# A change to a kernel

A Trainium2 kernel in raw Bass for eight cores. Each change is traced through the code before it is run; then its result is given, and at the end why.

## The inputs

From the reference program:

~~~python
D_MODEL = 1024
BATCH = 4
SEQ = 8192
DEPTH = 1
DEC_BATCH = 16
DEC_SEQ = 64
PAST_LEN = 1024
CHUNK = 64
POOL_WINDOWS = (2, 4, 8, 16)
N_POOL_GROUPS = len(POOL_WINDOWS)
POOL_WIDTH = D_MODEL // 2
POOL_GROUP_DIM = POOL_WIDTH // N_POOL_GROUPS
POOL_HIST = max(POOL_WINDOWS) - 1
GMLP_CHUNK = 128
N_GMLP_HEADS = 4
GMLP_WIDTH = D_MODEL - POOL_WIDTH
GMLP_HEAD_DIM = GMLP_WIDTH // N_GMLP_HEADS
MIX_WIDTH = POOL_WIDTH + GMLP_WIDTH
IN_WIDTH = POOL_WIDTH + 2 * GMLP_WIDTH
D_FF = 4 * D_MODEL
EPS = 1e-6
kernel_name = "hymba_pool_gmlp_stream_step"
def setup_inputs(seed: int = 0) -> dict:
    key = jax.random.key(seed)
    ks = jax.random.split(key, 16)
    f32 = jnp.float32
    nrm = lambda k, s, sc: jax.random.normal(k, s, f32) * sc
    return {
        "x_prompt": nrm(ks[0], (BATCH, SEQ, D_MODEL), 1.0),
        "x_sample": nrm(ks[1], (DEC_BATCH, DEC_SEQ, D_MODEL), 1.0),
        "state_pool": nrm(ks[2], (DEPTH, DEC_BATCH, POOL_HIST, POOL_WIDTH), 1.0),
        "norm1_g": 1.0 + nrm(ks[3], (DEPTH, D_MODEL), 0.02),
        "w_in": nrm(ks[4], (DEPTH, D_MODEL, IN_WIDTH), D_MODEL ** -0.5),
        "pool_w": nrm(ks[5], (DEPTH, N_POOL_GROUPS, POOL_GROUP_DIM, POOL_GROUP_DIM), POOL_GROUP_DIM ** -0.5),
        "pool_scale": 1.0 + nrm(ks[6], (DEPTH, POOL_WIDTH), 0.1),
        "gmlp_ws": nrm(ks[7], (DEPTH, N_GMLP_HEADS, GMLP_CHUNK, GMLP_CHUNK), GMLP_CHUNK ** -0.5),
        "gmlp_b": 1.0 + nrm(ks[8], (DEPTH, N_GMLP_HEADS, GMLP_CHUNK), 0.1),
        "w_out": nrm(ks[9], (DEPTH, MIX_WIDTH, D_MODEL), MIX_WIDTH ** -0.5),
        "norm2_g": 1.0 + nrm(ks[10], (DEPTH, D_MODEL), 0.02),
        "w_up": nrm(ks[11], (DEPTH, D_MODEL, D_FF), D_MODEL ** -0.5),
        "w_down": nrm(ks[12], (DEPTH, D_FF, D_MODEL), D_FF ** -0.5),
        "normf_g": 1.0 + nrm(ks[13], (D_MODEL,), 0.02),
    }
~~~

## The kernel

This version passes the check below. Parts that the changes do not touch are left out, as marked.

~~~python
import contextlib
import numpy as np
import concourse.bass as bass
import concourse.mybir as mybir
from concourse.bass_utils import run_bass_kernel_spmd
F32 = mybir.dt.float32
BF16 = mybir.dt.bfloat16
I32 = mybir.dt.int32
AF = mybir.ActivationFunctionType
ALU = mybir.AluOpType
NCORES = 8
D = 1024
NT = 3
TOK = NT * 128
TB = [0, 3, 6, 10, 14, 18, 22, 26, 30, 33]
UB = [0, 3] + list(range(6, 33, 2)) + [33]
NS, NU, NB = len(TB) - 1, len(UB) - 1, TB[-1]
LAST, LASTU, LASTB = NS - 1, NU - 1, NB - 1
AW = 16 + TOK
NRING = 5
NXB = 10
NHB = 3
NSTG = 2
EPS = 1e-6
RSQRT_MAGIC = 0x5f3759df
PORD = (3, 6, 2, 1, 5, 7, 4)
USES = {1: ((0, 0, 1), (1, 1, 1)), 2: ((1, 0, 1), (1, 1, -1)), 3: ((0, 1, 1), (1, 1, 1)), 4: ((0, 0, 1), (1, 0, 1)),
        5: ((0, 0, 1), (0, 1, -1)), 6: ((1, 1, 1),), 7: ((0, 0, 1),)}
COMBOS = ((3, (1, 0), (1, 1), 1), (6, (0, 0), (1, 0), 1), (1, (0, 0), (1, 1), -1), (7, (0, 1), (1, 1), 1), (4, (0, 1), (0, 0), 1))
UPO = (0, 2, 4, 6, 1, 3, 5, 7)
POOL_W = (2, 4, 8, 16)
C_INV, C_PSC, C_HIST, NCONST = 0, 64, 68, 196
def unit_of(t):
    return max(u for u in range(NU) if UB[u] <= t)
def tile_of(t):
    return max(j for j in range(NS) if TB[j] <= t)
def units_of(j):
    return [u for u in range(NU) if tile_of(UB[u]) == j]
def wide(u):
    return (UB[u + 1] - UB[u]) * 128
def chunks(u):
    return (4, 2) if wide(u) == 256 else (2, 4)
def squared(t):
    return tile_of(t) < 2 or tile_of(t) == LAST
class Sig:
    def __init__(self, name, step=1):
        self.name, self.step, self.n, self.sem, self.at = name, step, 0, None, {}
    def hit(self, *key):
        self.n += self.step
        self.at[key] = self.n
        return self.sem, self.step
class Eng:
    def __init__(self, e):
        self.e, self.seen = e, {}
    def wait_ge(self, sig, *key):
        if self.e is None:
            return
        v = sig.at[key]
        if self.seen.get(sig.name, 0) < v:
            self.e.wait_ge(sig.sem, v)
            self.seen[sig.name] = v
class Count:
    def op(self, *a, **k):
        return self
    matmul = transpose = activation = tensor_tensor = tensor_scalar = op
    scalar_tensor_tensor = tensor_copy = reciprocal = memset = op
    dma_start = then_inc = op
def opening():
    s = [("fill", 8, None), ("g1b", 0), ("g1b", 1),
         ("sq1", 0), ("fill", 6, ("x", 0)), ("fill", 2, ("sq", 0)), ("va1", 0), ("sr1", 0), ("rc1", 0), ("ap1", 0),
         ("fill", 3, ("rs", 0)),
         ("sq1", 2), ("va1", 2), ("trp1", 0), ("sq1", 1), ("va1", 1), ("sr1", 2), ("rc1", 2), ("ap1", 2), ("sqh",),
         ("sr1", 1), ("rc1", 1), ("ap1", 1), ("fill", 6, ("sq", 2)), ("vh", 0, 0, 0), ("fill", 5, ("rs", 2)),
         ("trp1", 2), ("sq1", 4), ("fill", 2, ("rs", 1)), ("trp1", 1), ("chh",), ("cc1", 4), ("ap1", 4), ("aph",),
         ("sq1", 3), ("vh", 0, 2, 0), ("vh", 0, 1, 0), ("wi", 0, 2), ("trp1", 4), ("wi", 0, 3), ("halot",),
         ("vh", 1, 1, 0), ("halom",), ("cc1", 3), ("ap1", 3), ("wi", 0, 0), ("trp1", 3), ("pl", 0, 0), ("wi", 0, 1),
         ("sq1", 5), ("cc1", 5), ("ap1", 5),
         ("vh", 1, 1, 1), ("vh", 1, 0, 0), ("vh", 0, 0, 1), ("vh", 1, 0, 1), ("vh", 0, 1, 1), ("vh", 0, 2, 1),
         ("pl", 0, 1), ("wi", 0, 4), ("trp1", 5), ("wi", 0, 5), ("pl", 0, 2), ("wi", 0, 6), ("vh", 1, 2, 0), ("pl", 0, 3), ("ah", 0),
         ("pw",), ("vh", 1, 2, 1), ("wi", 0, 7), ("wi", 1, 4), ("wi", 1, 5), ("wi", 1, 0), ("gm", 0, 0), ("mx", 0, 0), ("wi", 1, 1),
         ("gm", 0, 1), ("mx", 0, 1), ("wi", 1, 2), ("gm", 0, 2), ("mx", 0, 2), ("wi", 1, 3), ("gm", 0, 3), ("mx", 0, 3)]
    s += [("fold", 0, g) for g in range(4)] + [("pl", 1, 0)] + [("fold", 1, g) for g in range(4)]
    s += [("rl", 4), ("pl", 1, 1), ("wo", 0, 0, 0), ("wo", 0, 0, 1), ("ap2", 0), ("sq2", 0), ("wo", 0, 1, 0),
          ("wo", 0, 1, 1), ("va2", 0), ("ap2", 1), ("sq2", 1), ("wo", 0, 2, 0), ("va2", 1), ("trp2", 0),
          ("wo", 0, 2, 1), ("ap2", 2), ("sq2", 2), ("pl", 1, 2), ("wi", 1, 6), ("trp2", 1), ("wi", 1, 7), ("pl", 1, 3), ("ah", 1),
          ("va2", 2), ("trp2", 2), ("gm", 1, 0), ("mx", 1, 0),
          ("pup", 0, 0, 0, 0), ("gm", 1, 1), ("mx", 1, 1), ("pup", 0, 0, 0, 1), ("gm", 1, 2), ("mx", 1, 2),
          ("pup", 0, 0, 0, 2), ("gm", 1, 3), ("mx", 1, 3), ("pup", 0, 0, 0, 3), ("pup", 0, 0, 1, 0), ("pup", 0, 0, 1, 1), ("wo", 1, 0, 0),
          ("wo", 1, 0, 1), ("ap2", 3), ("sq2", 3), ("wo", 1, 1, 0),
          ("va2", 3), ("wo", 1, 1, 1), ("ap2", 4), ("sq2", 4), ("trp2", 3), ("wo", 1, 2, 0), ("va2", 4), ("wo", 1, 2, 1), ("ap2", 5),
          ("sq2", 5), ("trp2", 4), ("va2", 5), ("pup", 0, 0, 1, 2), ("trp2", 5),
          ("pup", 0, 0, 1, 3)]
    s += [("st", q) for q in range(4)]
    return s
def weave(steps, into):
    return [x for k, st in enumerate(steps) for x in [st] + into.get(k, [])]
def front(u):
    nb, t0 = UB[u + 1] - UB[u], UB[u]
    f = [[("v", u, n)] for n in range(nb)] + ([[("vc",)]] if u == LASTU else [])
    f += [[("wi", u, 0), ("wi", u, 1)], [("wi", u, 2), ("pl", u, 0), ("wi", u, 3)], [("pl", u, 1), ("wi", u, 4), ("wi", u, 5)],
          [("wi", u, 6), ("wi", u, 7), ("pl", u, 2)], [("pl", u, 3), ("ah", u)] + ([("so",)] if u == LASTU else []),
          [("gm", u, k) for k in range(4)] + [("mx", u, 0)], [("mx", u, 1), ("mx", u, 2)], [("mx", u, 3)]]
    w = []
    for n in range(nb):
        w += [[("wo", u, n, 0), ("wo", u, n, 1)] + ([("ap2", t0 + n)] if squared(t0) else []) + [("sq2", t0 + n)]]
    return f, w
def norm2(u):
    ts = range(UB[u], UB[u + 1])
    return [("va2", t) for t in ts] if squared(UB[u]) else [("ch2", u)] + [("ap2", t) for t in ts]
def xconv(u, c0, c1):
    return [[("xt", u, c), ("xc", u, c)] for c in range(c0, c1)]
def put(into, at, *lists):
    for k, x in enumerate(lists):
        into.setdefault(at + k, []).extend(x)
def pair_mid():
    s = []
    for c in range(4):
        for h in range(2):
            q = 4 * c + h
            s += [("pup", i, c, h, m) for i in range(2) for m in range(4) if (i, c) != (0, 0)] + [("rl", q + 5), ("st", q + 4)]
        for hh in range(2):
            q = 4 * c + 2 + hh
# ... lines 123 to 125 left out
    for i in range(2):
        for hh in range(2):
            s += [("pdn", i, 3, hh, n) for n in range(NT)]
            if i == 1:
                s += [("rl", 19 + hh)]
    at = {st: k for k, st in enumerate(s)}
    into = {}
    for c in range(4):
        downs = [st for st in s if st[0] == "pdn" and st[2] == c]
        for i in range(5):
            put(into, at[downs[2 * i + (3 if c == 0 else 1)]], [("bc", c, i), ("bs", c, i)])
    a = at[("pup", 1, 0, 0, 0)]
    put(into, a, [("xt", 2, 0), ("xt", 2, 1)])
    a = at[("pdn", 0, 0, 0, 0)]
    put(into, a, [("sq1", 6)], [("sq1", 7)], [("xc", 2, 0), ("xt", 2, 2)], [("xc", 2, 1), ("xt", 2, 3)], [("ch1", 2), ("sq1", 8)], [("dg", 2), ("sq1", 9)])
    a = at[("pdn", 0, 0, 1, 0)]
    put(into, a, [], [("ch1", 3)], [("xc", 2, 2), ("xt", 3, 0)], [], [("xc", 2, 3), ("xt", 3, 1)])
    put(into, at[("pup", 0, 1, 0, 1)], [], [], [], [("dg", 3)])
    spots = [k for k, st in enumerate(s) if st[0] in ("pup", "pdn")]
    k0 = spots.index(at[("pup", 0, 1, 0, 1)])
    for u in (2, 3):
        f, w = front(u)
        for part in f:
            put(into, spots[k0], part)
            k0 += 1
        put(into, spots[k0 - len(f) + 1], [("rb", u)])
        for c, k in enumerate((0, 1, 9, 10)):
            put(into, spots[k0 + k], [("xc", u + 1, c)] + ([("xt", u + 1, c + 2)] if c < 2 else []))
        if u == 3:
            put(into, spots[k0 - len(f)], [("xt", 4, 0), ("xt", 4, 1)])
        k0 += 4
        for part in w:
            put(into, spots[k0], part)
            k0 += 1
        put(into, spots[k0], [("ch2", u)])
        put(into, spots[k0 + 1], [("ap2", UB[u])])
        if u == 2:
            put(into, spots[k0 + 2], [("ap2", 7)])
        k0 += 8
    put(into, at[("pdn", 0, 3, 0, 0)], [("trp2", 6), ("ap2", 9)], [("trp2", 7)], [("trp2", 8)])
    put(into, at[("pdn", 0, 3, 1, 0)], [("trp2", 9)])
    put(into, at[("pdn", 0, 3, 1, 2)], [("sqf", 0), ("sqf", 1), ("sqf", 2), ("chf", 0)])
    put(into, at[("pdn", 1, 3, 0, 0)], [("apf", 0), ("ys", 0)], [("apf", 1), ("ys", 1)], [("apf", 2), ("ys", 2)],
        [("xl", 10), ("xl", 11), ("xl", 12)])
    return weave(s, into)
def period(j):
# ... lines 172 to 182 left out
    if j < LAST:
        tn = [t for t in range(TB[j + 1] + 2, TB[j + 2]) if t > 12]
        un = units_of(j + 1)
        put(into, 8, [("xl", t) for t in tn])
        for u, at in ((un[0], 17 if j == 2 else 8), (un[1], 26)):
            ts = range(UB[u], UB[u + 1])
            put(into, at, *[[("sq1", t)] for t in ts])
            put(into, at + 2, [("ch1", u)], [("dg", u)])
        put(into, 22 if j == 2 else 15, [("rb", un[0])])
        for c in range(4 if j > 2 else 0):
# ... lines 193 to 238 left out
NLOADS = 16 + 22 * 6 + 16
def build_nc():
    nc = bass.Bass("TRN2", target_bir_lowering=False, dynamic_dma_scratch_size=8192)
    def din(name, shape, dt=F32):
        return nc.dram_tensor(name, list(shape), dt, kind="ExternalInput").ap()
    def dout(name, shape, dt=F32):
        return nc.dram_tensor(name, list(shape), dt, kind="ExternalOutput").ap()
# ... lines 246 to 266 left out
    scr = nc.dram_tensor("scr", [16, 128, 8, 512], BF16, kind="Internal").ap()
    cmb = nc.dram_tensor("cmb", [8, 2, 128, 8, 512], BF16, kind="Internal").ap()
    TL = opening() + pair_mid()
# ... lines 270 to 272 left out
    for st in TL:
        if st[0] in ("ap1", "ap2", "aph"):
            hb_of[st] = len(hb_seq) % NHB
            hb_seq.append(st)
    with contextlib.ExitStack() as es:
        def sb(name, shape, dt):
            return es.enter_context(nc.sbuf_tensor(name, list(shape), dt))
        X = sb("X", [128, NXB, D], F32)
        XH = X[0:16, 6, :]
        HB = [sb(f"HB{j}", [128, D], BF16) for j in range(NHB)]
        HT = sb("HT", [128, 8, 256], BF16)
        H2T0 = sb("H2T0", [128, 8, 512], BF16)
        A = sb("A", [128, 4, AW], F32)
        PQ = [sb(f"PQ{j}", [128, AW], F32) for j in range(2)]
        DT = sb("DT", [128, 4, 256], BF16)
        UT = sb("UT", [128, 4, 256], BF16)
        V = sb("V", [128, 2, 512], BF16)
        S = sb("S", [128, 5, 16, 256], BF16)
        SFLAT = S[:].rearrange("p a k t -> p (a k t)")
        ST = SFLAT[:, 0:32 * TOK].rearrange("p (m t) -> p m t", t=TOK)
        S4 = S[:, 0:4, :, :].rearrange("p (f h) k t -> p f h k t", f=2)
        QUAD = {"A11": S[:, 0, :, :], "A21": S[:, 1, :, :], "A12": S[:, 2, :, :], "A22": S[:, 3, :, :], "E1": S[:, 4, :, :]}
        CB = [SFLAT[:, 12288 + 2048 * b:14336 + 2048 * b].rearrange("p (k c) -> p k c", c=512) for b in range(2)]
        G1B = SFLAT[:, 12288:14336].bitcast(F32)
        H2T = [H2T0[:, :, 0:TOK], SFLAT[:, 16384:16384 + 8 * TOK].rearrange("p (k t) -> p k t", t=TOK)]
        STG = [sb(f"STG{b}", [128, 512], F32) for b in range(NSTG)]
        VF = STG[0][:]
        HT0 = ST[:, 8:16, :]
        HTH = SFLAT[:, 0:128].rearrange("p (k t) -> p k t", t=16)
        DT0 = SFLAT[:, 14336:14336 + 4 * TOK].rearrange("p (k t) -> p k t", t=TOK)
        PWT = SFLAT[:, 15872:16384].rearrange("p (g c) -> p g c", g=4)
        ONE = SFLAT[0:1, 2304:2560].bitcast(F32)
        WIN = sb("WIN", [128, 3, 4096], BF16)
        WINC = WIN[:, 0:2, :].rearrange("p q (h k c) -> p q h k c", h=2, k=8)
        WINV = WIN[:, 2, :].rearrange("p (h k c) -> p h k c", h=2, k=8)
        WOUT = sb("WOUT", [128, 2, 8, 512], BF16)
        RING = [sb(f"RING{s}", [128, 8, 512], BF16) for s in range(NRING)]
# ... lines 310 to 313 left out
        GFB = sb("GFB", [128, D], F32)
        WARM = sb("WARM", [1, 1], F32)
        JUNK = sb("JUNK", [128, D], BF16)
        ONES = sb("ONES", [128, 128], F32)
        IDB = sb("IDB", [128, 128], BF16)
        PWF = S[:, 4, 12:16, :].rearrange("p k t -> p (k t)").bitcast(F32).rearrange("p (g c) -> p g c", g=4)
        CST = sb("CST", [128, NCONST], F32)
        PSC = CST[:, C_PSC:C_PSC + 4]
        INVC = CST[:, C_INV:C_INV + 64]
        HSA = CST[:, C_HIST:C_HIST + 128].rearrange("p (g s t) -> p g s t", s=2, t=16)
        WSMT = sb("WSMT", [128, 4, 128], BF16)
        WSMTS = sb("WSMTS", [128, 4, 128], BF16)
        BB = sb("BB", [128, 4, 128], F32)
        GT = PQ[0]
        KINDS = ("1", "2", "f", "h")
        SS = {k: sb("SS" + k, [128, 14], F32) for k in KINDS}
        RS = {k: sb("RS" + k, [128, 14], F32) for k in KINDS}
        VAR = {k: sb("VAR" + k, [128, 14], F32) for k in KINDS}
        NWT, NW2 = sb("NWT", [128, 14], F32), sb("NW2", [128, 14], F32)
        ps = es.enter_context(nc.psum_tensor("ps", [128, 8, 512], F32))
        ROW = ST[0:1, 0:6, :].rearrange("p a b -> p (a b)").bitcast(F32)
        WRAW = RING[4]
        sigs = {}
        def sig(name, step=1):
            sigs[name] = Sig(name, step)
            return sigs[name]
        P_FILL, P_G1, P_TR, P_WI, P_V, P_GM, P_WO = (sig("p_" + n) for n in ("fill", "g1", "tr", "wi", "v", "gm", "wo"))
        P_FOLD, P_HALO, P_UP, P_DN, P_DM = (sig("p_" + n) for n in ("fold", "halo", "up", "dn", "dm"))
        A_SQ, A_RT, A_HT, A_A, A_U, A_V, A_RE = (sig("a_" + n) for n in ("sq", "rt", "ht", "a", "u", "v", "re"))
        A_FOLD, A_HALO, A_Y, A_XC = (sig("a_" + n) for n in ("fold", "halo", "y", "xc"))
        D_SET, D_G1, D_BC, D_AC, D_PA, D_A, D_UF, D_RS, D_VA, D_HB, D_DT, D_AH = (sig("d_" + n) for n in ("set", "g1", "bc", "ac", "pa", "a", "uf", "rs", "va", "hb", "dt", "ah"))
        D_GT, D_MX, D_WO, D_ST, D_DN, D_Y, D_PW, D_C = (sig("d_" + n) for n in ("gt", "mx", "wo", "st", "dn", "y", "pw", "c"))
        XL = [sig(f"xl{b}", 16) for b in range(NXB)]
        XS = [sig(f"xs{b}", 16) for b in range(2)]
        YS = [sig(f"ys{b}", 16) for b in range(NXB)]
        YT = [sig(f"yt{b}", 16) for b in range(2 * NT)]
        RL = [sig(f"rl{s}", 16) for s in range(NRING)]
        RC = [sig(f"rc{s}", 16) for s in range(NRING)]
        SCS = [sig(f"scs{s}", 16) for s in range(NRING)]
        LD = {k: sig("ld_" + k, 16) for k in ("row", "g1c", "id", "xh", "w00", "w01", "w10", "w11", "w20", "w21", "cst", "pw", "wsa", "wsb",
                                              "bb", "wr0", "wr1", "wo0", "wo1", "g2", "wsc", "wsd", "gf")}
        XT = [sig(f"xt{b}", 16) for b in range(NSTG)]
        CBS = [sig(f"cbs{b}", 16) for b in range(2)]
        P_RB, A_RB, D_DG = sig("p_rb"), sig("a_rb"), sig("d_dg")
        OUT = [sig(f"out{k}", 16) for k in range(4)]
        def xb(t):
            return X[:, t % NXB, :]
        def xl(t):
            return XS[t] if t < 2 else XL[t % NXB]
        def rl(seq):
            return (RC if seq < 16 else RL)[seq % NRING]
        def hbuf(kind, *a):
            return HB[hb_of[(kind,) + a]]
        def ht(u):
            return (HT0, H2T[1])[u] if u < 2 else HT[:, :, 0:wide(u)]
        def h2t(j):
            return H2T[j] if j < 2 else H2T0[:, :, 0:(TB[j + 1] - TB[j]) * 128]
        def part(name, u):
            if u > 1:
                return {"DT": DT, "UT": UT, "MIXT": UT, "V": V}[name]
            if (name, u) == ("DT", 0):
                return DT0
            o = {"DT": (None, 16), "UT": (24, 20), "MIXT": (24, 20), "V": (4, 28)}[name][u]
            t = ST[:, o:o + 4, :]
            return t.rearrange("p a b -> p (a b)").rearrange("p (n c) -> p n c", c=512) if name == "V" else t
        def segs(u):
            if u == LASTU:
                return [(16, 0, 64), (96, 64, 64)]
            return [(16, 0, wide(u))]
        def prev(u):
            return 0 if u == 2 else u - 1
        def xrow(u):
            w = wide(u)
            return R1[u % 2][:, 0:w].rearrange("q (n t) -> q n t", t=128)
        def quads(j, m):
            if j == LAST:
                return ST[:, m, :]
            q, m4 = UPO[m // 4], m % 4
            return S4[:, q % 2, :, (q // 2) * 4 + m4, :]
        def shaped(j, o):
            return o[:, 0:TOK] if j == LAST else o.rearrange("p (h t) -> p h t", h=2)
        LHS = {3: "A11", 6: "E1", 2: "A21", 1: "E1", 5: "A11", 7: "A12", 4: "A22"}
        NEED = {3: None, 6: "E1", 2: "A21", 1: "E1b", 5: "A11", 7: "A12", 4: None}
        def sources(seq):
            gi, q = divmod(seq - 16, 22)
            if gi < 6 and q < 8:
                return [(slice(0, 8), scr[UPO[q]], ("s", UPO[q]))]
            if gi < 6:
                p, h = PORD[(q - 8) // 2], (q - 8) % 2
                if p in (2, 5):
                    o, kk = (8, 0) if p == 2 else (12, 4)
                    return [(slice(4 * r, 4 * r + 4), scr[o + 2 * h + r][:, kk:kk + 4, :], ("s", o + 2 * h + r)) for r in range(2)]
                return [(slice(0, 8), cmb[p, h], ("c", p, 2 * h + 1))]
            q = seq - 148
            return [(slice(0, 8), scr[q], ("s", q))]
        def src_of(seq):
            c, r = divmod(seq, 4)
            return (w_up[2 * c + r], 2 * c + r) if r < 2 else (w_down[r - 2, c], 8 + (r - 2) * 4 + c)
        stored = {src_of(q)[1]: q for q in range(16)}
        combo_at = {p: i for i, (p, _, _, _) in enumerate(COMBOS)}
        def slot_users(seq):
            if seq < 16:
                c, r = divmod(seq, 4)
                if r < 2:
                    return [(P_UP, ("p", 1, c, r, 3)), (SCS[seq % NRING], (src_of(seq)[1],))]
                return [(P_DN, ("p", 1, c, r - 2, NT - 1)), (SCS[seq % NRING], (src_of(seq)[1],)), (D_BC, (c, 4))]
            gi, q = divmod(seq - 16, 22)
            if gi < 6:
                return [(P_UP, (gi + 2, 4 * q + 3))] if q < 8 else [(P_DM, (gi + 2, PORD[(q - 8) // 2], (q - 8) % 2))]
            q = seq - 148
            return [(P_UP, (LAST, 4 * q + 3))] if q < 8 else [(P_DN, (LAST, (q - 8) // 4, (q - 8) % 4, NT - 1))]
        bank_of = {}
        def mlp_done(t):
            j = tile_of(t)
            return (D_DN, ("p", j, 3, 1, t - TB[j])) if j < 2 else (D_PA, (j, PORD[-1]))
        def pe_program(e, x):
            free = [(b, None) for b in range(8)]
            def take(key, evac):
                b, last = free.pop(0)
                if last is not None:
                    e.wait_ge(last[0], *last[1])
                bank_of[key] = b
                open_[key] = (b, evac)
                return ps[:, b, :]
            def bank(key):
                return ps[:, bank_of[key], :]
            def close(key):
                free.append(open_.pop(key))
            open_ = {}
            def win_ready(p, h):
                e.wait_ge(LD[f"w{p}{h}"], 0)
            def ht_ready(u, n):
                if u < 2:
                    e.wait_ge(A_HT, 1, UB[u] + n)
                else:
                    e.wait_ge(A_XC, u, chunks(u)[0] - 1)
            def h2_ready(j):
                for t in range(TB[j], TB[j + 1]):
                    e.wait_ge(A_HT, 2, t)
            fills = 0
            for st in TL:
                k = st[0]
                if k == "fill":
                    e.wait_ge(D_SET, "zero")
                    if st[2] is not None:
# ... lines 459 to 461 left out
                        elif what == "sq":
                            e.wait_ge(A_SQ, "1", t)
                        else:
                            e.wait_ge(D_RS, "1", t)
                    for _ in range(st[1]):
                        o = take(("fill", fills), (P_FILL, (fills,)))
# ... lines 468 to 488 left out
                elif k == "halot":
                    e.wait_ge(D_HB, "aph")
                    o = take(st, (A_HT, (0, 0))).bitcast(BF16)
                    for c in range(8):
# ... lines 493 to 658 left out
        def tail_pieces(n):
            return [(0, 512)] if n < NT - 1 else [(0, 256), (256, 512)]
        def act_program(e, x):
            def bank(key):
                return ps[:, bank_of[key], :]
            junk = [0]
            def square(kind, t, src, width, *key):
                p = src.shape[0]
                if junk[0]:
                    e.wait_ge(A_SQ, "j", junk[0])
                x.activation(out=JUNK[0:p, 0:width], in_=src, func=AF.Square,
                             accum_out=SS[kind][0:p, t:t + 1]).then_inc(*A_SQ.hit(*key))
                junk[0] += 1
                A_SQ.at[("j", junk[0])] = A_SQ.n
            e.wait_ge(D_SET, "one")
            x.dma_start(out=PWF[:, 0, :], in_=ident[:, :]).then_inc(*LD["id"].hit(0))
            x.activation(out=WARM[:], in_=ONE[0:1, 0:1], func=AF.Sqrt).then_inc(*A_RT.hit("warm"))
            for st in TL:
                k = st[0]
                if k == "sq1":
                    t = st[1]
                    e.wait_ge(xl(t), t)
                    if t >= NXB:
                        e.wait_ge(D_RS, "1", t - NXB)
                    square("1", t % NXB, xb(t), D, "1", t)
                elif k == "sq2":
# ... lines 685 to 687 left out
                    if t >= NXB:
                        e.wait_ge(D_RS, "2", t - NXB)
                    square("2", t % NXB, xb(t), D, "2", t)
                elif k == "sqf":
                    t = st[1]
                    sg, key = mlp_done(t)
                    e.wait_ge(sg, *key)
                    if t >= NXB:
                        e.wait_ge(D_RS, "f", t - NXB)
                    square("f", t % NXB, xb(t), D, "f", t)
                elif k == "sqh":
                    e.wait_ge(LD["xh"], 0)
                    e.wait_ge(D_SET, "ssh")
                    square("h", 0, XH, D, "h", 0)
                elif k == "sr1":
                    kind, t = "1", st[1]
                    e.wait_ge(D_VA, kind, t)
                    x.activation(out=RS[kind][:, t % NXB:t % NXB + 1], in_=VAR[kind][:, t % NXB:t % NXB + 1],
                                 func=AF.Sqrt).then_inc(*A_RT.hit(kind, t))
                elif k in ("trp1", "trp2"):
                    t, kind = st[1], int(k[3])
                    j = tile_of(t)
                    n = t - TB[j]
                    e.wait_ge(P_TR, kind, t)
                    if kind == 1:
                        dst = ht(j)
                        if j == 1:
                            e.wait_ge(P_FILL, nfill - 1)
# ... lines 716 to 726 left out
                    x.activation(out=dst[:, :, n * 128:n * 128 + 128],
                                 in_=bank(st).bitcast(BF16)[:, 0:1024].rearrange("p (k t) -> p k t", t=128),
                                 func=AF.Copy).then_inc(*A_HT.hit(kind, t))
                elif k == "halot":
                    e.wait_ge(P_TR, 0, 0)
                    x.activation(out=HTH[:], in_=bank(st).bitcast(BF16)[:, 0:128].rearrange("p (k t) -> p k t", t=16),
                                 func=AF.Copy).then_inc(*A_HT.hit(0, 0))
                elif k == "halom":
                    e.wait_ge(P_HALO, 0)
                    x.activation(out=A[:, :, 0:16], in_=bank(st)[:, 0:64].rearrange("p (m t) -> p m t", t=16),
# ... lines 737 to 769 left out
                elif k == "v" or (k == "vh" and st[3] == 1):
# ... lines 771 to 777 left out
                    else:
                        e.wait_ge(P_GM, prev(u), 3)
                        e.wait_ge(D_RS, "1", t)
                        dst = V[:, n, :]
                        if t == LASTB:
                            e.wait_ge(A_XC, LASTU, chunks(LASTU)[0] - 1)
                            dst = VF
                        x.activation(out=dst, in_=src, func=AF.Gelu_apprx_tanh, scale=RS["1"][:, t % NXB:t % NXB + 1]).then_inc(*A_V.hit(u, n))
                elif k == "fold":
                    hh, q = st[1], st[2]
# ... lines 788 to 810 left out
                elif k == "tl":
# ... lines 812 to 820 left out
                    e.wait_ge(D_VA, "t", n)
                    x.activation(out=RS[kd][:, 10:11], in_=VAR[kd][:, 10:11], func=AF.Sqrt).then_inc(*A_RT.hit("t", n))
                    e.wait_ge(D_RS, "t", n)
                    x.activation(out=xb(t)[:, 0:512], in_=xb(t)[:, 0:512], func=AF.Copy,
                                 scale=RS[kd][:, 10:11]).then_inc(*A_Y.hit(n))
                    e.wait_ge(A_Y, n)
                    x.dma_start(out=yall[t * 128:(t + 1) * 128, 0:512], in_=xb(t)[:, 0:512]).then_inc(*YT[n].hit(0))
        def dve_program(e, x):
            def bank(key):
                return ps[:, bank_of[key], :]
            def newton(kind, c0, c1, names):
                VR, Y = VAR[kind][:, c0:c1], RS[kind][:, c0:c1]
                N1, N2 = NWT[:, c0:c1], NW2[:, c0:c1]
                x.tensor_scalar(out=VR, in0=SS[kind][:, c0:c1], scalar1=1.0 / D, scalar2=EPS, op0=ALU.mult,
                                op1=ALU.add).then_inc(*D_C.hit("now"))
                e.wait_ge(D_C, "now")
                x.tensor_scalar(out=Y.bitcast(I32), in0=VR.bitcast(I32), scalar1=-0.5, scalar2=float(RSQRT_MAGIC), op0=ALU.mult,
                                op1=ALU.add).then_inc(*D_C.hit("now"))
                for r in range(3):
                    e.wait_ge(D_C, "now")
                    x.tensor_tensor(out=N1, in0=Y, in1=Y, op=ALU.mult).then_inc(*D_C.hit("now"))
                    e.wait_ge(D_C, "now")
                    x.scalar_tensor_tensor(out=N2, in0=N1, scalar=-0.5, in1=VR, op0=ALU.mult, op1=ALU.mult).then_inc(*D_C.hit("now"))
                    e.wait_ge(D_C, "now")
                    ins = x.scalar_tensor_tensor(out=Y, in0=N2, scalar=1.5, in1=Y, op0=ALU.add, op1=ALU.mult)
                    if r < 2:
                        ins.then_inc(*D_C.hit("now"))
                ins.then_inc(*D_RS.hit(*names[0]))
                for nm in names[1:]:
                    D_RS.at[nm] = D_RS.n
            def newton_col(kind, t):
                c = t % NXB
                VH, Y, N2 = VAR[kind][:, c:c + 1], RS[kind][:, c:c + 1], NWT[:, c:c + 1]
                x.tensor_scalar(out=VH, in0=SS[kind][:, c:c + 1], scalar1=-0.5 / D, scalar2=-0.5 * EPS, op0=ALU.mult,
                                op1=ALU.add).then_inc(*D_C.hit("now"))
                e.wait_ge(D_C, "now")
                x.tensor_scalar(out=Y.bitcast(I32), in0=VH.bitcast(I32), scalar1=-0.5,
                                scalar2=float(RSQRT_MAGIC - (1 << 30) - (1 << 22)), op0=ALU.mult,
                                op1=ALU.add).then_inc(*D_C.hit("now"))
                for r in range(3):
                    e.wait_ge(D_C, "now")
                    x.scalar_tensor_tensor(out=N2, in0=Y, scalar=VH, in1=Y, op0=ALU.mult, op1=ALU.mult).then_inc(*D_C.hit("now"))
                    e.wait_ge(D_C, "now")
                    ins = x.scalar_tensor_tensor(out=Y, in0=N2, scalar=1.5, in1=Y, op0=ALU.add, op1=ALU.mult)
                    if r < 2:
                        ins.then_inc(*D_C.hit("now"))
                ins.then_inc(*D_RS.hit(kind, t))
            def hb_free(st):
                at = hb_seq.index(st)
                if at >= NHB:
                    old = hb_seq[at - NHB]
                    if old[0] == "aph":
                        e.wait_ge(P_TR, 0, 0)
                    else:
                        e.wait_ge(P_TR, int(old[0][2]), old[1])
            def down_add(t, ps_, c0, c1):
                e.wait_ge(D_RS, "2", t)
                return x.scalar_tensor_tensor(out=xb(t)[:, c0:c1], in0=ps_, scalar=RS["2"][:, t % NXB:t % NXB + 1], in1=xb(t)[:, c0:c1],
                                              op0=ALU.mult, op1=ALU.add)
            prev_mx[0] = None
            x.memset(H2T0[:, 0:1, :], 0.0).then_inc(*D_SET.hit("zero"))
            x.memset(ONE[:], 1.0).then_inc(*D_SET.hit("one"))
            x.memset(ONES[:], 1.0).then_inc(*D_SET.hit("ones"))
            x.memset(WSMT[:], 0.0).then_inc(*D_SET.hit("wsm"))
            x.memset(WSMTS[:], 0.0).then_inc(*D_SET.hit("wsms"))
            x.memset(SS["h"][:], 0.0).then_inc(*D_SET.hit("ssh"))
            e.wait_ge(LD["id"], 0)
            x.tensor_copy(out=IDB[:], in_=PWF[:, 0, :]).then_inc(*D_SET.hit("id"))
            for st in TL:
                k = st[0]
                if k == "g1b":
                    h = st[1]
                    e.wait_ge(P_G1, h)
                    x.tensor_copy(out=G1B[:, h * 512:(h + 1) * 512], in_=bank(st)).then_inc(*D_G1.hit(h))
                elif k in ("va1", "va2"):
                    kind, t = k[2], st[1]
                    e.wait_ge(A_SQ, kind, t)
                    if kind == "2" and t >= NXB and squared(t - NXB):
                        sg, key = mlp_done(t - NXB)
                        e.wait_ge(sg, *key)
                    ins = x.tensor_scalar(out=VAR[kind][:, t % NXB:t % NXB + 1], in0=SS[kind][:, t % NXB:t % NXB + 1], scalar1=1.0 / D, scalar2=EPS,
                                          op0=ALU.mult, op1=ALU.add)
                    if kind == "1":
                        ins.then_inc(*D_VA.hit(kind, t))
                    else:
                        ins.then_inc(*D_C.hit("now"))
                        e.wait_ge(D_C, "now")
                        x.reciprocal(out=RS["2"][:, t % NXB:t % NXB + 1], in_=VAR["2"][:, t % NXB:t % NXB + 1]).then_inc(*D_RS.hit("2", t))
                elif k == "rc1":
                    kind, t = "1", st[1]
                    e.wait_ge(A_RT, kind, t)
                    x.reciprocal(out=RS[kind][:, t % NXB:t % NXB + 1], in_=RS[kind][:, t % NXB:t % NXB + 1]).then_inc(*D_RS.hit(kind, t))
                elif k == "wi" and st[1] >= 2:
                    u, m = st[1:]
                    w = wide(u)
                    src = bank(st)
                    e.wait_ge(P_WI, u, m)
                    e.wait_ge(A_RB, u)
                    if m < 4:
                        e.wait_ge(D_AH, u - 1)
                        if u < LASTU:
                            ins = x.tensor_tensor(out=A[:, m, 16:16 + w].rearrange("p (n t) -> p n t", t=128),
# ... lines 923 to 931 left out
                elif k == "dg":
                    u = st[1]
                    n, c0 = wide(u) // 128, UB[u] % NXB
                    e.wait_ge(D_RS, "1", UB[u + 1] - 1)
                    e.wait_ge(D_SET, "id")
                    if u > 3:
                        e.wait_ge(D_UF, u - 2, 3)
                    x.tensor_tensor(out=R1[u % 2][:, 0:n * 128].rearrange("p (n t) -> p n t", n=n), in0=IDB[:].unsqueeze(1).to_broadcast([128, n, 128]),
                                    in1=RS["1"][:, c0:c0 + n].unsqueeze(2).to_broadcast([128, n, 128]), op=ALU.mult).then_inc(*D_DG.hit(u))
                elif k == "bc":
                    c, i = st[1:]
# ... lines 943 to 946 left out
                    if n < 2:
                        e.wait_ge(P_WO, 0, NT - 1, 1)
                        e.wait_ge(D_HB, "ap1", 5)
                    else:
                        e.wait_ge(CBS[n % 2], *divmod(n - 2, 5))
                    sl = [RING[(4 * c + 2 + hh) % NRING][:, 4 * f:4 * f + 4, :] for hh, f in (a, b)]
                    x.tensor_tensor(out=CB[n % 2], in0=sl[0], in1=sl[1], op=ALU.add if sign > 0 else ALU.subtract).then_inc(*D_BC.hit(c, i))
                elif k == "ac":
                    j, name, q = st[1:]
# ... lines 956 to 975 left out
                elif k == "pa":
                    j, p = st[1:]
                    e.wait_ge(P_DM, j, p, 1)
                    for th, hh, sign in USES[p]:
                        for b in range(2):
                            t = TB[j] + 2 * th + b
                            e.wait_ge(D_HB, "ap2", t)
                            if p != PORD[0]:
                                e.wait_ge(D_PA, j, PORD[PORD.index(p) - 1])
                            dst = xb(t)[:, hh * 512:hh * 512 + 512]
                            ins = x.tensor_tensor(out=dst, in0=dst, in1=bank(("dm", j, p, b)), op=ALU.add if sign > 0 else ALU.subtract)
                    ins.then_inc(*D_PA.hit(j, p))
                elif k == "cc1":
                    e.wait_ge(A_SQ, "1", st[1])
                    newton_col("1", st[1])
                elif k == "chh":
                    e.wait_ge(A_SQ, "h", 0)
                    newton("h", 0, 1, [("h", 0)])
                elif k in ("ch1", "ch2", "chf"):
                    kind, u = k[2], st[1]
                    ts = range(UB[u], UB[u + 1])
                    for t in ts:
                        if kind == "1" and t >= NXB and unit_of(t - NXB) >= 2:
                            e.wait_ge(A_V, unit_of(t - NXB), t - NXB - UB[unit_of(t - NXB)])
                        if kind == "2" and t >= NXB and squared(t - NXB):
                            sg, key = mlp_done(t - NXB)
                            e.wait_ge(sg, *key)
                        e.wait_ge(A_SQ, kind, t)
                    c0 = ts[0] % NXB
                    newton(kind, c0, c0 + len(ts), [(kind, t) for t in ts])
                elif k == "ap1":
                    t = st[1]
                    e.wait_ge(D_G1, 1)
                    e.wait_ge(xl(t), t)
                    e.wait_ge(D_RS, "1", t)
                    hb_free(st)
                    x.scalar_tensor_tensor(out=hbuf(*st)[:], in0=xb(t), scalar=RS["1"][:, t % NXB:t % NXB + 1], in1=G1B[:], op0=ALU.mult,
                                           op1=ALU.mult).then_inc(*D_HB.hit(*st))
                elif k == "ap2":
# ... lines 1015 to 1021 left out
                    else:
                        e.wait_ge(D_RS, "2", t)
                        x.scalar_tensor_tensor(out=hbuf(*st)[:], in0=xb(t), scalar=RS["2"][:, t % NXB:t % NXB + 1], in1=G2B[:], op0=ALU.mult,
                                               op1=ALU.mult).then_inc(*D_HB.hit(*st))
                elif k == "aph":
                    e.wait_ge(D_RS, "h", 0)
                    e.wait_ge(D_G1, 1)
                    hb_free(st)
                    x.scalar_tensor_tensor(out=hbuf("aph")[0:16, :], in0=XH, scalar=RS["h"][0:16, 0:1], in1=G1B[0:16, :], op0=ALU.mult,
                                           op1=ALU.mult).then_inc(*D_HB.hit("aph"))
                elif k == "pw":
                    e.wait_ge(LD["pw"], 0)
# ... lines 1034 to 1037 left out
                elif k == "pl":
# ... lines 1039 to 1042 left out
                        e.wait_ge(LD["cst"], 0)
                    else:
                        e.wait_ge(D_AH, u - 1)
                        if u > 1:
                            e.wait_ge(P_WO, prev(u), wide(prev(u)) // 128 - 1, 1)
                    if prev_mx[0] is not None:
                        e.wait_ge(D_MX, *prev_mx[0])
                    W = 160 if u == LASTU else 16 + wide(u)
                    cur, sh = A[:, q, :], 1
                    for lvl in range(q + 1):
                        lo = 2 * sh - 1
                        dst = PQ[lvl % 2]
                        e.wait_ge(D_C, "now")
                        x.tensor_tensor(out=dst[:, lo:W], in0=cur[:, lo:W], in1=cur[:, lo - sh:W - sh],
                                        op=ALU.add).then_inc(*D_C.hit("now"))
                        cur = dst
                        sh *= 2
                    e.wait_ge(D_C, "now")
                    dt = part("DT", u)
                    if u == 0:
                        x.scalar_tensor_tensor(out=dt[:, q, :], in0=cur[:, 16:16 + TOK], scalar=1.0 / POOL_W[q], in1=A[:, q, 16:16 + TOK],
                                               op0=ALU.mult, op1=ALU.subtract).then_inc(*D_C.hit("now"))
                        x.tensor_tensor(out=T16, in0=cur[:, 16:32], in1=INVC[:, q * 16:(q + 1) * 16],
                                        op=ALU.mult).then_inc(*D_C.hit("now"))
                        e.wait_ge(D_C, "now")
# ... lines 1068 to 1084 left out
                elif k == "vc":
                    e.wait_ge(A_V, LASTU, 0)
                    x.tensor_copy(out=V[:, 0, :], in_=VF).then_inc(*D_C.hit("vcast"))
                    D_C.at[("now",)] = D_C.n
                elif k == "mx":
                    u, q = st[1], st[2]
# ... lines 1091 to 1098 left out
                    if npr > 0:
                        ins = x.tensor_tensor(out=GT[:, 0:npr * 128].rearrange("p (n c) -> p n c", c=128),
                                              in0=src[:, 0:npr * 128].rearrange("p (n c) -> p n c", c=128),
                                              in1=BB[:, q, :].unsqueeze(1).to_broadcast([128, npr, 128]), op=ALU.add)
                    if npr < nb:
                        ins = x.tensor_tensor(out=GT[:, npr * 128:nb * 128].rearrange("p (n c) -> p n c", c=64),
# ... lines 1105 to 1112 left out
                elif k == "wo":
# ... lines 1114 to 1116 left out
                    e.wait_ge(xl(t), t)
                    e.wait_ge(A_SQ, "1", t)
                    if u < 2:
                        e.wait_ge(D_HB, "ap1", t)
                    x.tensor_tensor(out=xb(t)[:, hh * 512:(hh + 1) * 512], in0=bank(st), in1=xb(t)[:, hh * 512:(hh + 1) * 512],
                                    op=ALU.add).then_inc(*D_WO.hit(u, n, hh))
                elif k == "pup":
                    i, c, half, m4 = st[1:]
# ... lines 1125 to 1147 left out
                elif k == "apf":
                    t = st[1]
                    e.wait_ge(D_RS, "f", t)
                    e.wait_ge(LD["gf"], 0)
                    x.scalar_tensor_tensor(out=xb(t), in0=xb(t), scalar=RS["f"][:, t % NXB:t % NXB + 1], in1=GFB[:], op0=ALU.mult,
                                           op1=ALU.mult).then_inc(*D_Y.hit(t))
                elif k == "tl":
# ... lines 1155 to 1157 left out
                    S = SS[kd]
                    pieces = tail_pieces(n)
                    e.wait_ge(A_SQ, "t", n, 0)
                    x.tensor_tensor(out=xb(t)[:, 0:512], in0=xb(t)[:, 0:512], in1=GFB[:, 0:512], op=ALU.mult).then_inc(*D_C.hit("now"))
                    x.tensor_scalar(out=S[:, 10:11], in0=S[:, 10:11], scalar1=D * EPS, scalar2=None, op0=ALU.add).then_inc(*D_C.hit("now"))
                    for pi, (c0, c1) in enumerate(pieces):
                        e.wait_ge(P_DN, "tl", n, pi)
                        down_add(t, bank(("tl", n, pi))[:, 0:c1 - c0], 512 + c0, 512 + c1).then_inc(*D_DN.hit("tl", n, pi))
                        if pi + 1 < len(pieces):
                            e.wait_ge(A_SQ, "t", n, 1 + pi)
                            e.wait_ge(D_C, "now")
                            x.tensor_tensor(out=S[:, 10:11], in0=S[:, 10:11], in1=S[:, 11 + pi:12 + pi], op=ALU.add).then_inc(*D_C.hit("now"))
                    lc = 10 + len(pieces)
                    e.wait_ge(A_SQ, "t", n, len(pieces))
                    e.wait_ge(D_C, "now")
                    x.tensor_scalar(out=VAR[kd][:, 10:11], in0=S[:, lc:lc + 1], scalar1=S[:, 10:11], scalar2=1.0 / D, op0=ALU.add,
                                    op1=ALU.mult).then_inc(*D_VA.hit("t", n))
                    e.wait_ge(A_RT, "t", n)
                    x.reciprocal(out=RS[kd][:, 10:11], in_=RS[kd][:, 10:11]).then_inc(*D_RS.hit("t", n))
                    e.wait_ge(D_RS, "t", n)
                    x.scalar_tensor_tensor(out=xb(t)[:, 512:1024], in0=xb(t)[:, 512:1024], scalar=RS[kd][:, 10:11], in1=GFB[:, 512:1024],
                                           op0=ALU.mult, op1=ALU.mult).then_inc(*D_Y.hit(t))
        prev_mx = [None]
        def pool_program(e, x):
            def load(dst, src, name):
                x.dma_start(out=dst, in_=src).then_inc(*LD[name].hit(0))
            def win(p, h):
                load(WIN[:, p, h * 2048:h * 2048 + 2048], w_in[p, h], f"w{p}{h}")
            def xload(t):
                x.dma_start(out=xb(t), in_=xall[t * 128:(t + 1) * 128, :]).then_inc(*xl(t).hit(t))
            def ring(seq):
                x.dma_start(out=RING[seq % NRING][:], in_=src_of(seq)[0]).then_inc(*rl(seq).hit(seq))
# ... lines 1190 to 1219 left out
            xload(9)
            e.wait_ge(A_SQ, "h", 0)
            e.wait_ge(D_HB, "aph")
            xload(6)
            for st in TL:
# ... lines 1225 to 1249 left out
        def sp_program(e, x):
# ... lines 1251 to 1295 left out
            for s in YS:
                if s.n:
                    e.wait_ge(s, list(s.at)[-1][0])
            for s in YT + OUT:
                e.wait_ge(s, 0)
# ... lines 1301 to 1303 left out
        for s in sigs.values():
            s.n = 0
            s.sem = es.enter_context(nc.semaphore(s.name))
        block = es.enter_context(nc.Block())
        @block.tensor
        def _(x):
            pe_program(Eng(x), x)
        @block.scalar
        def _(x):
            act_program(Eng(x), x)
        @block.vector
        def _(x):
            dve_program(Eng(x), x)
        @block.gpsimd
        def _(x):
            pool_program(Eng(x), x)
        @block.sync
        def _(x):
            sp_program(Eng(x), x)
    return nc
_NC_CACHE = {}
def kernel(x_prompt, x_sample, state_pool, norm1_g, w_in, pool_w, pool_scale, gmlp_ws, gmlp_b,
# ... lines 1326 to 1330 left out
    B, S, _ = x_prompt.shape
# ... lines 1332 to 1336 left out
    def cols(w, n):
        w = np.asarray(w, f32)[0]
        return cc(w.reshape(8, 128, n, 512).transpose(2, 1, 0, 3))
    wd = np.asarray(w_down, f32)[0].reshape(4, 8, 128, 2, 512).transpose(3, 0, 2, 1, 4)
    wi = np.asarray(w_in, f32)[0].reshape(8, 128, 3, 512)
# ... lines 1342 to 1380 left out
    rs = res.results
# ... lines 1382 to 1397 left out
~~~

## The check

Each version is built for the chip and then run in the instruction-level simulator with its race detector on. The run must end, and the outputs must be finite and agree with the reference within bounds. A version can fail by a data race, a semaphore race, a deadlock, NaN or inf, wrong values, a read of memory that it has not written, or a refusal by the build. The simulator fills memory that was never written with NaN and refuses most reads of bytes that still belong to an earlier tile.

## Change 1, to the kernel above

~~~diff
--- before.py
+++ after.py
@@ -70,11 +70,11 @@
          ("sq1", 0), ("fill", 6, ("x", 0)), ("fill", 2, ("sq", 0)), ("va1", 0), ("sr1", 0), ("rc1", 0), ("ap1", 0),
          ("fill", 3, ("rs", 0)),
          ("sq1", 2), ("va1", 2), ("trp1", 0), ("sq1", 1), ("va1", 1), ("sr1", 2), ("rc1", 2), ("ap1", 2), ("sqh",),
-         ("sr1", 1), ("rc1", 1), ("ap1", 1), ("fill", 6, ("sq", 2)), ("vh", 0, 0, 0), ("fill", 5, ("rs", 2)),
-         ("trp1", 2), ("sq1", 4), ("fill", 2, ("rs", 1)), ("trp1", 1), ("chh",), ("cc1", 4), ("ap1", 4), ("aph",),
-         ("sq1", 3), ("vh", 0, 2, 0), ("vh", 0, 1, 0), ("wi", 0, 2), ("trp1", 4), ("wi", 0, 3), ("halot",),
-         ("vh", 1, 1, 0), ("halom",), ("cc1", 3), ("ap1", 3), ("wi", 0, 0), ("trp1", 3), ("pl", 0, 0), ("wi", 0, 1),
-         ("sq1", 5), ("cc1", 5), ("ap1", 5),
+         ("sr1", 1), ("rc1", 1), ("ap1", 1), ("fill", 6, ("sq", 2)), ("vah",), ("vh", 0, 0, 0), ("fill", 5, ("rs", 2)),
+         ("trp1", 2), ("sq1", 4), ("va1", 4), ("srh",), ("fill", 2, ("rs", 1)), ("trp1", 1), ("sr1", 4), ("rc1", 4), ("ap1", 4), ("rch",),
+         ("aph",), ("sq1", 3), ("va1", 3), ("vh", 0, 2, 0), ("vh", 0, 1, 0), ("sr1", 3), ("wi", 0, 2), ("trp1", 4), ("rc1", 3), ("ap1", 3),
+         ("wi", 0, 3), ("halot",), ("vh", 1, 1, 0), ("halom",), ("sq1", 5), ("va1", 5), ("sr1", 5), ("wi", 0, 0), ("trp1", 3), ("pl", 0, 0),
+         ("wi", 0, 1), ("rc1", 5), ("ap1", 5),
          ("vh", 1, 1, 1), ("vh", 1, 0, 0), ("vh", 0, 0, 1), ("vh", 1, 0, 1), ("vh", 0, 1, 1), ("vh", 0, 2, 1),
          ("pl", 0, 1), ("wi", 0, 4), ("trp1", 5), ("wi", 0, 5), ("pl", 0, 2), ("wi", 0, 6), ("vh", 1, 2, 0), ("pl", 0, 3), ("ah", 0),
          ("pw",), ("vh", 1, 2, 1), ("wi", 0, 7), ("wi", 1, 4), ("wi", 1, 5), ("wi", 1, 0), ("gm", 0, 0), ("mx", 0, 0), ("wi", 1, 1),
@@ -142,7 +142,7 @@
     put(into, a, [], [("ch1", 3)], [("xc", 2, 2), ("xt", 3, 0)], [], [("xc", 2, 3), ("xt", 3, 1)])
     put(into, at[("pup", 0, 1, 0, 1)], [], [], [], [("dg", 3)])
     spots = [k for k, st in enumerate(s) if st[0] in ("pup", "pdn")]
-    k0 = spots.index(at[("pup", 0, 1, 0, 1)])
+    k0 = spots.index(at[("pup", 0, 1, 0, 3)])
     for u in (2, 3):
         f, w = front(u)
         for part in f:
@@ -699,8 +699,8 @@
                     e.wait_ge(LD["xh"], 0)
                     e.wait_ge(D_SET, "ssh")
                     square("h", 0, XH, D, "h", 0)
-                elif k == "sr1":
-                    kind, t = "1", st[1]
+                elif k in ("sr1", "srh"):
+                    kind, t = ("1", st[1]) if k == "sr1" else ("h", 0)
                     e.wait_ge(D_VA, kind, t)
                     x.activation(out=RS[kind][:, t % NXB:t % NXB + 1], in_=VAR[kind][:, t % NXB:t % NXB + 1],
                                  func=AF.Sqrt).then_inc(*A_RT.hit(kind, t))
@@ -848,23 +848,6 @@
                 ins.then_inc(*D_RS.hit(*names[0]))
                 for nm in names[1:]:
                     D_RS.at[nm] = D_RS.n
-            def newton_col(kind, t):
-                c = t % NXB
-                VH, Y, N2 = VAR[kind][:, c:c + 1], RS[kind][:, c:c + 1], NWT[:, c:c + 1]
-                x.tensor_scalar(out=VH, in0=SS[kind][:, c:c + 1], scalar1=-0.5 / D, scalar2=-0.5 * EPS, op0=ALU.mult,
-                                op1=ALU.add).then_inc(*D_C.hit("now"))
-                e.wait_ge(D_C, "now")
-                x.tensor_scalar(out=Y.bitcast(I32), in0=VH.bitcast(I32), scalar1=-0.5,
-                                scalar2=float(RSQRT_MAGIC - (1 << 30) - (1 << 22)), op0=ALU.mult,
-                                op1=ALU.add).then_inc(*D_C.hit("now"))
-                for r in range(3):
-                    e.wait_ge(D_C, "now")
-                    x.scalar_tensor_tensor(out=N2, in0=Y, scalar=VH, in1=Y, op0=ALU.mult, op1=ALU.mult).then_inc(*D_C.hit("now"))
-                    e.wait_ge(D_C, "now")
-                    ins = x.scalar_tensor_tensor(out=Y, in0=N2, scalar=1.5, in1=Y, op0=ALU.add, op1=ALU.mult)
-                    if r < 2:
-                        ins.then_inc(*D_C.hit("now"))
-                ins.then_inc(*D_RS.hit(kind, t))
             def hb_free(st):
                 at = hb_seq.index(st)
                 if at >= NHB:
@@ -892,22 +875,22 @@
                     h = st[1]
                     e.wait_ge(P_G1, h)
                     x.tensor_copy(out=G1B[:, h * 512:(h + 1) * 512], in_=bank(st)).then_inc(*D_G1.hit(h))
-                elif k in ("va1", "va2"):
-                    kind, t = k[2], st[1]
+                elif k in ("va1", "va2", "vah"):
+                    kind, t = (k[2], st[1]) if k != "vah" else ("h", 0)
                     e.wait_ge(A_SQ, kind, t)
                     if kind == "2" and t >= NXB and squared(t - NXB):
                         sg, key = mlp_done(t - NXB)
                         e.wait_ge(sg, *key)
                     ins = x.tensor_scalar(out=VAR[kind][:, t % NXB:t % NXB + 1], in0=SS[kind][:, t % NXB:t % NXB + 1], scalar1=1.0 / D, scalar2=EPS,
                                           op0=ALU.mult, op1=ALU.add)
-                    if kind == "1":
+                    if kind != "2":
                         ins.then_inc(*D_VA.hit(kind, t))
                     else:
                         ins.then_inc(*D_C.hit("now"))
                         e.wait_ge(D_C, "now")
                         x.reciprocal(out=RS["2"][:, t % NXB:t % NXB + 1], in_=VAR["2"][:, t % NXB:t % NXB + 1]).then_inc(*D_RS.hit("2", t))
-                elif k == "rc1":
-                    kind, t = "1", st[1]
+                elif k in ("rc1", "rch"):
+                    kind, t = ("1", st[1]) if k == "rc1" else ("h", 0)
                     e.wait_ge(A_RT, kind, t)
                     x.reciprocal(out=RS[kind][:, t % NXB:t % NXB + 1], in_=RS[kind][:, t % NXB:t % NXB + 1]).then_inc(*D_RS.hit(kind, t))
                 elif k == "wi" and st[1] >= 2:
@@ -985,12 +968,6 @@
                             dst = xb(t)[:, hh * 512:hh * 512 + 512]
                             ins = x.tensor_tensor(out=dst, in0=dst, in1=bank(("dm", j, p, b)), op=ALU.add if sign > 0 else ALU.subtract)
                     ins.then_inc(*D_PA.hit(j, p))
-                elif k == "cc1":
-                    e.wait_ge(A_SQ, "1", st[1])
-                    newton_col("1", st[1])
-                elif k == "chh":
-                    e.wait_ge(A_SQ, "h", 0)
-                    newton("h", 0, 1, [("h", 0)])
                 elif k in ("ch1", "ch2", "chf"):
                     kind, u = k[2], st[1]
                     ts = range(UB[u], UB[u + 1])
@@ -1052,7 +1029,8 @@
                     for lvl in range(q + 1):
                         lo = 2 * sh - 1
                         dst = PQ[lvl % 2]
-                        e.wait_ge(D_C, "now")
+                        if (u, q, lvl) != (0, 0, 0):
+                            e.wait_ge(D_C, "now")
                         x.tensor_tensor(out=dst[:, lo:W], in0=cur[:, lo:W], in1=cur[:, lo - sh:W - sh],
                                         op=ALU.add).then_inc(*D_C.hit("now"))
                         cur = dst
~~~

### Trace

1. The diff, in order.
 - `opening()`: `chh` and `cc1` for tiles 4, 3, 5 become `vah/srh/rch` and `va1/sr1/rc1`. `sq1 5` and the `ap1` steps move. Touches SS, VAR, RS of kinds "1" and "h", and D_VA, A_RT, D_RS.
 - `pair_mid`: the start of `front(2)` moves from pup (0,1,0,1) to pup (0,1,0,3).
 - ACT: `sr1` also serves `srh`.
 - DVE: `newton_col` is removed; `va*` takes "h"; `rc1` also serves `rch`; the `cc1` and `chh` branches go.
 - `pl`: the first D_C wait is skipped at (0,0,0).

2. Order of the opening. Every engine walks the one list TL, so a cycle needs a wait on a later step.
 - Tile 4: `sq1 4`, `va1 4` (waits A_SQ), `sr1 4` (waits D_VA), `rc1 4` (waits A_RT), `ap1 4` (waits D_RS). All ascend.
 - Halo: `sqh`, `vah`, `srh`, `rch`, `aph`. Ascends.
 - Tile 3: `sq1 3`, `va1 3`, `sr1 3`, `rc1 3`, `ap1 3`, `trp1 3`. Tile 5: `sq1 5`, `va1 5`, `sr1 5`, `rc1 5`, `ap1 5`, `trp1 5`. Both ascend.
 - D_VA hits run 0, 2, 1, h, 4, 3, 5, values 1 to 7. ACT takes them as 0, 2, 1, h, 4, 3, 5, so the `seen` filter skips nothing it needs.
 - The A_RT increments come in that same sequence after "warm". DVE meets them as 0, 2, 1, 4, h, 3, 5, so its wait for 4 also covers h, which ACT issued earlier and whose increment is counted below it.

3. HB rotation. Old order of `ap1`/`aph`: 0, 2, 1, 4, aph, 3, 5. New order: 0, 2, 1, 4, aph, 3, 5. With NHB=3, `ap1 4` needs P_TR of tile 0, `aph` of tile 2, `ap1 3` of tile 1, `ap1 5` of tile 4. Their `trp1` steps stand earlier, `trp1 4` before `ap1 3` included. PE's `halot` waits `D_HB "aph"`, also earlier. The PE steps keep their sequence: fill 6, vh 0 0 0, fill 5, trp1 2, fill 2, trp1 1, vh, vh, wi 0 2, trp1 4, wi 0 3, halot, and on. Bank assignment in the opening is therefore the same.

4. Does the new `vah` read unwritten bytes? It reads `SS["h"][:, 0:1]` on 128 partitions, while `square("h", 0, XH, ...)` writes only 0:16. `x.memset(SS["h"][:], 0.0)` wrote the rest; ACT waits `D_SET "ssh"` before the square, and `vah` waits that square. Rows 16 to 127 give VAR = 1e-6, root 1e-3, reciprocal 1000, all finite. `aph` reads RS rows 0:16 under `D_RS ("h",0)`, which `rch` hits.

5. RS columns 3, 4, 5 now have ACT as their first writer. Did a reader or writer precede? Each is a first use; `ap1` reads after `rc1`, and `rc1` runs behind A_RT. A later `newton` over VAR column 3 on DVE comes after `rc1 3`, whose A_RT wait covers ACT's read of VAR. Nothing is left unordered. The same-engine hazard the Trainium skill warns of, a `[P,1]` scalar read stale by the next Vector instruction, is met by the explicit `e.wait_ge(D_RS, "1", t)` in `ap1`. The Sqrt-plus-reciprocal route is already the one for tiles 0 to 2, and its rounding is far below bf16.

6. The removed blocks' waits: A_SQ for "1" and "h". Both reappear in `va*`. The inner D_C chain belonged only to the removed Newton rounds.

7. The D_C key. The epilogue resets `s.n` but not `s.at`, so a "now" wait in the emitting pass before any D_C hit would look up a value left by an earlier counting pass, and could hang. Which DVE step first waits "now"? `va1`, `vah`, `rc1`, `rch`, `ap1`, `aph` use none. `vh 0 0 0` stood before `chh` in the old list too, with no D_C hit ahead of it, so its unseen DVE branch cannot depend on one. `pl 0 0` at lvl 0 is guarded; it then hits D_C, and the next wait, after the level loop, reads the fresh value 1. For q=1, lvl 0, the value comes from the preceding `pl`.
 Does the skipped wait order something? PQ[0] is written there for the first time, and A comes from ACT; the waits for it are partly in left-out lines 1039 to 1042, which the diff does not alter. No prior DVE work feeds this add.

8. `pair_mid` by spot number. Lines 123 to 125 are left out; `downs[2 * i + 3]` up to index 11 agrees with 12 downs per c. Then c=0 has 8+12 spots, c=1 starts at 20, pup (0,1,0,1) is 21 and (0,1,0,3) is 23.
 - u=2: len(f)=10, spots 23 to 32; `rb 2` at 24; `xc 3` at 33, 34, 42, 43; wo at 37, 38; `ch2` 39; `ap2` 40, 41.
 - u=3: f at 47 to 56; `rb 3` at 48; wo at 61, 62; `ch2` 63; `ap2 8` at 64.
 - Fixed neighbours: `dg 3` lands at spot 24, ahead of `rb 3` at 48. `xc 2` and `dg 2` lie in the c=0 downs, before 23. `trp2 6` and `ap2 9` are at spot 92, `trp2 8` at 94, after 64. `xc 4` ends at 67.
 Everything stays behind its producer.

9. New neighbours. `bc 1` on DVE sits at downs 37, 39, 41, 43, 45, so wo 2 at 37 now follows `bc 1 0`. `bc` writes CB, in S; wo writes X. `dg 3` writes R1[1] while unit 2 uses R1[0]. `bc` waits on CBS of an earlier `bs`, never on the front. HT is rewritten by `xc 3` at 33 after the last `wi 2` at 28, the same distance as before.

10. PSUM after the shift. Banks come from the FIFO `free`, and `take` waits the recorded evacuation of that bank's last owner, so any interleaving keeps a wait. Could it wait for a later step? `gm` 0 to 3 sit in one spot, `mx 3` two spots on; between them come about two pup or pdn takes plus the other banks, fewer than eight. No cycle shows.

11. `sq1 5` now runs before `trp1 3` on ACT and needs XL for tile 5. Its load is in left-out lines 1190 to 1219; the printed pool lines after `xload(9)` wait only on `sqh` and `aph`, both earlier than `sq1 5`. Nothing printed makes that load wait on a later step.

12. Weighing. The riskiest place is the first D_C wait; `if (u, q, lvl) != (0, 0, 0)` closes it. The riskiest new read is `vah`, closed by the memset with `D_SET "ssh"`. No printed line gives a fault, so a pass is expected, with the remainder of doubt on the hidden load order and the hidden DVE branches.

Verdict before the run: it passes the check (chance of passing: 88 in 100).

### Result

The version passed the check.

## Why change 1 passed

A near version deadlocked:

~~~text
DeadlockException: Deadlock detected!
simulate(): machine quiescent with 5 timeline(s) still parked — deadlock:
  Core 0: DVE waits for an instruction of its own.
  Core 0: DVE is stuck at I-9360 (EventSemaphore, just before kernel.py:1033): d_c (Sem142) is 0 and must be >= 585. DVE I-9361 (TensorTensor, kernel.py:1033) would add 1, but comes 1 instruction after this wait, on the same engine; 584 more instructions would add to it.
  Core 0: SP is stuck at I-12735 (EventSemaphore, just before kernel.py:1238): rc4 (Sem180) is 0 and must be >= 16. PL I-12569 (DMACopy, kernel.py:1166) would add 16, but comes 1 instruction after I-12568, where PL is stuck; 2 more instructions would add to it.
[cut]
~~~

From that version to this one:

~~~diff
--- before.py
+++ after.py
@@ -1030,5 +1030,6 @@
                         lo = 2 * sh - 1
                         dst = PQ[lvl % 2]
-                        e.wait_ge(D_C, "now")
+                        if (u, q, lvl) != (0, 0, 0):
+                            e.wait_ge(D_C, "now")
                         x.tensor_tensor(out=dst[:, lo:W], in0=cur[:, lo:W], in1=cur[:, lo - sh:W - sh],
                                         op=ALU.add).then_inc(*D_C.hit("now"))
~~~

The weak point is the first `pl` step's read of the key "now". `Sig.at` outlives the counting pass: before emission the code sets `s.n = 0` for each signal and leaves `at` alone. A wait on "now" that comes before any emitted `D_C` hit therefore asks for the final count of the earlier pass. In the kernel before the change, `chh`, `cc1` 4 and `cc1` 3 ran ahead of `("pl", 0, 0)`. Their 10, 7 and 7 hits gave the wait a fresh value, 24 by the printed lines. The change removes them, and the kind-"1" and "h" steps in their place hit `D_VA` and `D_RS` instead.

The line that keeps the new version right is `if (u, q, lvl) != (0, 0, 0):`. The near version lacked it. There `d_c` is 0 and must reach 585; the next Vector instruction adds 1 and 584 more would follow, 585 in all, which is the stale total. The Vector queue thus waits for its own later work. SP stands behind PL, and what PL waits for is cut from the message.

Skipping the wait loses no ordering that the printed lines show. The add reads `A`, which ACT writes for unit 0, and writes `PQ[0]` for the first time; the guards for `A` are in left-out lines. The rule comes from the code and is confirmed by the message.

On a chip. No chip run of this version is shown, and a pass in the simulator leaves that open.

The trace in hindsight. Step 7 decided it: it saw that `s.at` survives the reset, found `pl` 0 0 to be the first waiter, and named the guard. The near version's `d_c` value of 0 settles its doubt about unseen Vector branches: none hits `D_C` before that wait.

Step 6 is false in "belonged only to the removed Newton rounds": those hits, 24 before `pl` 0 0, also supplied the value that this step's first wait looked up. Step 7 in effect corrects it.

Step 8's spot numbers rest on 12 downs per `c`, inferred past left-out lines. Step 10's "fewer than eight" is an estimate, and step 11's load order is unseen. The pass shows that none of the three fails in the simulator; it does not confirm the counts.

To carry over. When instructions that increment a shared "latest" key are removed from a kernel that replays its step list, find the first remaining wait on that key and check that an emitted hit precedes it, because a value kept from the counting pass can ask for increments that come later on the same engine.
